# A change to a kernel

A Trainium2 kernel in raw Bass. Each change is traced through the code before it is run; then its result is given, and at the end why.

## The inputs

From the reference program:

~~~python
D_MODEL = 1024
BATCH = 1
SEQ = 256
DEPTH = 1
HEAD_DIM = 64
MIX_WIDTH = D_MODEL
ATTN_HEADS = 6
ATTN_KV_HEADS = 2
ATTN_GROUP = ATTN_HEADS // ATTN_KV_HEADS
ATTN_WIDTH = ATTN_HEADS * HEAD_DIM
ATTN_KV_WIDTH = ATTN_KV_HEADS * HEAD_DIM
WINDOW = 128
BLOCK_Q = 128
N_BUCKETS = 32
MAX_EXACT = N_BUCKETS // 2
MAX_DISTANCE = WINDOW
RWKV_HEADS = 6
RWKV_HEAD_DIM = 64
RWKV_WIDTH = RWKV_HEADS * RWKV_HEAD_DIM
D_DECAY_LORA = 32
D_AAA_LORA = 32
D_MV_LORA = 16
D_GATE_LORA = 64
RWKV_SHIFT_COLS = 3 * RWKV_WIDTH + D_DECAY_LORA + D_AAA_LORA + D_GATE_LORA
MEM_TOKENS = 256
MEM_HEADS = 4
MEM_WIDTH = MIX_WIDTH - ATTN_WIDTH - RWKV_WIDTH
IN_BASE = ATTN_WIDTH + 2 * ATTN_KV_WIDTH + RWKV_SHIFT_COLS + MEM_WIDTH
D_FF = 2816
CONV_WIDTH = 3
EPS = 1e-6
GN_EPS = 64e-5
L2_EPS = 1e-12
MOBA_HEADS = 8
MOBA_HEAD_DIM = 64
MOBA_BLOCK = 256
MOBA_TOPK = 3
MOBA_Q_CHUNK = 64
DIFF_HEADS = 4
DIFF_HEAD_DIM = 64
ATTN_Q_BLOCK = 128
ROPE_THETA = 10000.0
N_GROUPS = 4
EXPERT_TOPK = 2
def setup_inputs(seed=0):
    out = dict(first_inputs(seed))
    for name, value in second_inputs(seed + 1).items():
        if name != "x":
            out[name + "_2"] = value
    return out
def setup_inputs(seed=0):
    import zlib
    import numpy as np
    out = dict(_drawn_inputs(seed))
    spreads = {}
    factors = {'attn_q_norm': 3.748,
     'attn_k_norm': 3.945,
     'attn_sinks': 8.0,
     'rwkv_w2': 2.744,
     'rwkv_k_k': 3.917,
     'rwkv_ln_b': 7.286,
     'mem_norm_g': 5.857,
     'mem_q_norm': 8.0,
     'mem_k_norm': 8.0,
     'conv_b': 3.394,
     'b_ada_2': 3.362,
     'norm1_g_2': 8.0,
     'lambda_q1_2': 8.0,
     'lambda_k1_2': 8.0,
     'lambda_q2_2': 3.106,
     'lambda_k2_2': 7.409,
     'diff_subln_g_2': 8.0,
     'norm2_g_2': 7.447,
     'b_group_2': 8.0,
     'b_expert_2': 22.271,
     'final_g_2': 8.266}
    for name, (base, spread) in spreads.items():
        noise = np.random.default_rng([zlib.crc32(name.encode()), seed]).standard_normal(out[name].shape)
        drawn = base * np.exp(spread * noise) if base else spread * noise
        out[name] = jnp.asarray(drawn.astype(out[name].dtype))
    for name, factor in factors.items():
        out[name] = (out[name] * factor).astype(out[name].dtype)
    return out
~~~

## The kernel

This version passes the check below. Parts that the changes do not touch are left out, as marked.

~~~python
import math
import numpy as np
import concourse.bass as bass
from concourse import mybir
T = 256
D = 1024
NEG = -1.0e30
LAM0 = 0.8 - 0.6 * math.exp(-0.3 * 0)
NSLOT = 32
NE = 32
def const_layout():
    names = [("ident", 128), ("ones", 128), ("cos", 256), ("sin", 256),
# ... lines 13 to 74 left out
SEMS = ["par", "par1", "par2", "x_io", "mem", "cst", "cst2", "bias", "gb", "rt", "done", "go0", "go1", "go2",
        *[f"ring{i}" for i in range(10)],
        "pc", "par_v", "nsc", "nve", "npe", "nhi", "nlo", "ht1", "ft2", "fs_v", "fs_a",
# ... lines 78 to 84 left out
        "hi", "split", "half_mm", "u_z", "u_ev", "u_c", "u_v", "u_s", "a_hi", "a_lo", "dn_mm", "x_ffn", "q_ev", "rot0", "rot1", "rope",
# ... lines 86 to 98 left out
    def wait_ge(self, sem, value):
        if self.seen.get(id(sem), 0) < value:
            self.eng.wait_ge(sem, value)
            self.seen[id(sem)] = value
def block_kernel(nc, A, out):
    from contextlib import ExitStack
    F = mybir.dt.float32
    R = mybir.dt.float32r
# ... lines 107 to 110 left out
    MUL, ADD, SUB, MAX, MIN, EQ = ALU.mult, ALU.add, ALU.subtract, ALU.max, ALU.min, ALU.is_equal
# ... lines 112 to 115 left out
    with ctx:
        s = {n: ctx.enter_context(nc.semaphore("s_" + n)) for n in SEMS}
        def sb(name, off, n, dt=F):
            if off + n > 53208:
                raise ValueError(name)
            return nc.alloc_sbuf_tensor_at(name, [128, n], dt, offset=BASE + 4 * off)[:, :]
        def v(ap, n):
            return ap.rearrange("p (n t) -> p n t", n=n)
        def bc(ap, shape):
            return ap.to_broadcast(shape)
        psum_all = ctx.enter_context(nc.psum_tensor("ps", [128, 4096], F))[:, :]
        psum = [psum_all[:, 512 * i:512 * i + 512] for i in range(8)]
        scratch = nc.dram_tensor("bias_scratch", [6, 384], F, kind="Internal")
        RB, P1 = 12288, 31904
        slot = [sb(f"w{i}", 4096 * i, 4096) for i in range(6)]
        cst = sb("cst", 24576, CA)
        par = sb("par", 27008, 384)
        small = sb("small", 27392, 160)
        modc = sb("modc", 27552, 32)
        mods = sb("mods", 27584, 32)
        RK = sb("rk", 27616, 192)
        gb = [sb("g1b", 27808, 1024)]
        gq = sb("g2q", 28832, 256)
        X = sb("x", 29856, 2048)
        x = X.rearrange("p (b d) -> p b d", b=2)
        cst2 = sb("cst2", P1, CT - CA)
        L2 = sb("lora", P1 + 1664, 384)
        relb = sb("relb", P1 + 2048, 8)
        sink = sb("sink", P1 + 2056, 8)
        lamv = sb("lamv", P1 + 2064, 256)
        lt2 = sb("lt2", P1 + 2320, 128)
        rows = sb("rows", P1 + 2448, 384)
        Eb = sb("eb", P1 + 2832, 384)
        swb = sb("swb", P1 + 3216, 1536)
        swr = sb("swr", P1 + 4752, 1536)
        qk = sb("qk", P1 + 6288, 2048)
        va = sb("va", P1 + 9104, 256)
        vm = sb("vm", P1 + 8336, 512)
        kb = sb("kb", P1 + 8848, 256)
        cat = sb("cat", 41264, 2048)
        P_ = [sb(f"pr{i}", o, 512) for i, o in enumerate((44592, 45216, 45728))]
        PT_ = [sb(f"pt{i}", 46240 + 512 * i, 512) for i in range(2)]
        BT = sb("bt", P1 + 4752, 384)
        KT_ = sb("kt", P1 + 5136, 384)
        yn = [sb(f"yn{i}", P1 + 5520 + 384 * i, 384) for i in range(2)]
        AR = sb("ar", 49312, 1536)
        BK = [sb("bk0", 50848, 768), sb("bk1", 51616, 768)]
        Zf = sb("zf", 50848, 1536)
        cpad = sb("cpad", 52952, 256)
        Xm = sb("xmem", 50848, 2048)
        Xn = sb("xn", P1 + 6288, 2048)
        junk1 = sb("junk1", 49312, 1024)
        bs = cat[:, 768:1536]
        lt = sb("lt", 43312, 256)
        sqb = [sb(f"sq{i}", 43568 + 512 * i, 512) for i in range(2)]
        rs = sb("rs", 44592, 512)
        hT1 = sb("ht1", 45216, 2048)
        mT = sb("mt", 47264, 2048)
        hT_hi, hT_lo = sb("hth", 27808, 2048, R), sb("htl", P1 + 6800, 2048, R)
        slotr = [sb(f"wr{i}", 4096 * i, 4096, R) for i in range(3)]
        w_hi = [sb(f"wh{i}", o, 1024, R) for i, o in enumerate((P1 + 3216, P1 + 4240, P1 + 5264, 41264, 49312, 43568))]
        rqs, rqt, nsink, vmu, yss = (RK[:, o:o + n] for o, n in ((0, 20), (20, 20), (40, 6), (48, 12), (64, 24)))
        pz = sb("pz", RB, 2570)
        sh = sb("sh", RB + 2576, 2560)
        sg = sb("sg", RB + 5136, 768)
        av = sb("av", RB + 5904, 768)
        kk = sb("kk", RB + 6672, 768)
        Lz = sb("lz", RB + 7440, 774)
        kp = sb("kp", RB + 8216, 768)
        E2 = sb("e2", RB + 8984, 768)
        E1 = sb("e1", RB + 9752, 774)
        gg = sb("gg", RB + 10528, 768)
        VT = sb("vt", RB + 11296, 768)
        st_b = sb("st", RB + 12064, 192)
        MK = sb("mk", RB, 3072)
        Mrb = sb("mrb", RB + 3072, 1536)
        MBd = sb("mbd", RB + 4608, 768)
        Moff = sb("moff", RB + 5376, 768)
        XZ = sb("xz", RB + 6144, 1536)
        T1 = sb("t1", RB + 7680, 768)
        rhs_b = sb("rhs", RB + 8448, 384)
        sa_b = sb("sa", RB + 8832, 384)
        ysq = sb("ysq", RB + 9216, 384)
        acc67 = sb("acc67", 51376, 1024)
        acc = [sb(f"acc{i}", o, 512) for i, o in enumerate((43568, 52400, 44080, 47264, 47776, 48288))]
# ... lines 201 to 207 stand in the diff
        xn2 = sb("xn2", 47264, 2048)
        ht2 = sb("ht2", 49312, 2048)
        lacc, spare = slot[1][:, 1536:3584], slot[1][:, 3584:4096]
        Q = [sb(f"q{i}", 36000 + 1024 * i, 1024) for i in range(6)]
        rot = [sb("rot0", 42144, 512), sb("rot1", 49312, 512)]
        GM = sb("gm", 42656, 4096)
        P2 = [sb(f"sd{i}", 46752 + 512 * i, 512) for i in range(3)]
        PT2 = [sb(f"pd{i}", 48288 + 512 * i, 512) for i in range(2)]
        om = [sb(f"om{z}", 49824 + 1024 * z, 1024, R) for z in range(2)]
        OD = sb("od", 51872, 1024)
        mg = GM[:, 0:2048]
        mgr = [sb("mgr0", 46752, 2048, R), sb("mgr1", 42656, 2048, R)]
        sq3 = sb("sq3", 46752, 1024)
        rs3 = sb("rs3", 42144, 512)
        odr = [sb(f"odr{z}", 40096 + 1024 * z, 1024, R) for z in range(2)]
        more = [sb("w6", 36000, 4096), sb("w7", 48816, 4096), sb("w8", P1, 4096), sb("w9", 27808, 4096)]
        o_ = CL["OHB"][0]
        sgl = [cst[0:64, o_ + 256 * i:o_ + 256 * i + 256] for i in range(2)]
        hh = [cst[64:128, o_ + 256 * i:o_ + 256 * i + 256] for i in range(2)]
        gq2 = cst[:, CL["cos"][0]:CL["cos"][0] + 256]
        gt = sb("gt", 40096, 512)
        hts = [sb(f"hts{i}", 40096 + 128 * i, 128) for i in range(2)]
        Pw = sb("pw", 40352, 256)
        junk3 = sb("junk3", 40608, 1024)
        gf8, gf = sb("gf8", 46640, 128), sb("gf", 40608, 1024)
        X2 = sb("x2", 41632, 2048)
        w36, b36 = (cst[:, CL["sin"][0] + o:CL["sin"][0] + o + n] for o, n in ((0, 288), (288, 40)))
        Pl = [sb("pl0", 43680, 256), sb("pl1", 52912, 256)]
        tb = cst[:, o_ + 512:o_ + 648]
        turned_gs = [cst[:, o_ + 656 + 128 * i:o_ + 784 + 128 * i] for i in range(2)]
        nat, sumc, c36 = (cst[:, o_ + o:o_ + o + n] for o, n in ((912, 16), (928, 36), (964, 36)))
        shw = sb("shw", 42144, 288)
        ht3 = sb("ht3", 44704, 2048)
        ost = [sb(f"ost{i}", 44008 + 1024 * i, 1024) for i in range(2)]
        RT = sb("rout", 44008, 640)
        PwT = [sb(f"pwt{i}", 46128 + 256 * i, 256) for i in range(2)]
        xg = [sb(f"xg{i}", 46768 + 1024 * i, 1024) for i in range(2)]
        C = {n: cst[:, o:o + w] for n, (o, w) in CL.items() if o < CA}
        C.update({n: cst2[:, o - CA:o - CA + w] for n, (o, w) in CL.items() if CA <= o < CT})
        ident, ones = C["ident"], C["ones"]
        def sml(o, n):
            return small[:, o:o + n]
        nss, nrr = sml(0, 12), sml(12, 12)
        lam = sml(24, 6)
        st1 = [sml(30 + 8 * i, 8) for i in range(3)]
        st2 = [sml(54 + 6 * i, 6) for i in range(3)]
        Lm, eM = sml(90, 12), sml(102, 6)
        g8, cntf, cnti = sml(108, 1), sml(109, 1), sml(110, 1)
        pk = sml(120, 24)
        gpos, n_par = {}, 0
        for name, cnt in PARAMS:
            gpos[name] = n_par
            n_par += cnt
        n_first = gpos[""]
        def col(name, i=0, n=1):
            return par[:, gpos[name] + i:gpos[name] + i + n]
        plist, plist2 = [], []
        for name, cnt in PARAMS:
            if not name:
                continue
            r0 = gpos[name]
            if name in ("attn_q_norm", "attn_k_norm", "mem_q_norm", "mem_k_norm"):
                for h in range(2):
                    plist.append((rows[r0 % 128:r0 % 128 + 1, 128 * (r0 // 128) + 64 * h:128 * (r0 // 128) + 64 * h + 64], A[name]))
                continue
            flat = A[name]
            if name == "conv_w":
                flat = flat.rearrange("a i (t p) -> (a i t) p", p=128)
            elif name == "rwkv_r_k":
                flat = flat.rearrange("a (t h) d -> (a t) (h d)", h=2)
            else:
                flat = flat.rearrange("a (t p) -> (a t) p", p=128)
            i = 0
            while i < cnt:
                r = r0 + i
                m = min(cnt - i, 128 - r % 128)
                (plist2 if r >= 128 else plist).append((rows[r % 128:r % 128 + m, 128 * (r // 128):128 * (r // 128) + 128], flat[i:i + m, :]))
                i += m
        low_rank = [(L2[0:32, :], A["rwkv_w2"][0, :, :]), (L2[32:64, :], A["rwkv_a2"][0, :, :]), (L2[64:128, :], A["rwkv_g2"][0, :, :])]
        plist2.append((relb[64:96, 0:6], A["rel_bias"]))
# ... lines 288 to 312 left out
        FIRST_PARTS = 12
# ... lines 314 to 351 left out
        def run_columns(a, b):
            got, at = [], 0
            for run, (o, n) in zip(runs, RUNS):
                lo, hi = max(a, at), min(b, at + n)
                if lo < hi:
                    got.append(run[:, lo - at:hi - at])
# ... lines 358 to 377 left out
        def half_w(j):
            k = halves[j][1].shape[1]
            n = halves[j][1].shape[2]
            return [sp_r[j % 3][z][:, 0:k * n].rearrange("p (k n) -> p k n", k=k) for z in range(2)]
# ... lines 382 to 395 left out
        free = {b: [] for b in range(8)}
        kv, ka, kp_ = Count(), Count(), Count()
        def take(q, b):
            for w in free[b]:
                q.wait_ge(*w)
            return psum[b]
        def mm(q, o, l, r, start=True, stop=True):
            return q.eng.matmul(o, l, r, start=start, stop=stop, skip_group_check=True)
# ... lines 404 to 465 left out
        def later_norm_ve(q, n, src, dst):
# ... lines 467 to 473 left out
            for z in range(2):
                sl = slice(512 * z, 512 * z + 512)
# ... lines 476 to 478 left out
        def norm_ve(q, n, src, dst, after=(), hs=(0, 1), order=None):
# ... lines 480 to 507 left out
        def feat_ve(q, n, dst, gcol, sem, parts=None, hs=(0, 1)):
            e = q.eng
            for h in hs:
# ... lines 511 to 515 left out
                if parts is not None:
                    for k in range(0, 8, 4):
                        hi, lo = (v(p, 8)[:, k:k + 4, 128 * h:128 * h + 128] for p in parts)
                        q.wait_ge(s["nhi"], FIRST_PARTS + 4 * (n - 2) + 2 * h + k // 4 + 1)
                        e.tensor_tensor(lo, v(dst, 8)[:, k:k + 4, 128 * h:128 * h + 128], hi.bitcast(F), SUB).then_inc(s["nlo"], 1)
        def hi_sc(q, n, src, parts, sem, per, hs=(0, 1)):
            for h in hs:
                for k in range(0, 8, 4):
                    i = 2 * h + k // 4
                    sl = (slice(None), slice(k, k + 4), slice(128 * h, 128 * h + 128))
# ... lines 526 to 537 left out
        W_HI = {9: 0, 4: 1, 5: 3, 6: 2, ("q", 0): 1, ("q", 1): 5, 0: 4, 1: 0}
# ... lines 539 to 558 left out
        def w_lo_ve(q, w):
            ch, c0 = w_of(w)
            q.wait_ge(s["nhi"], HI_AT[w])
            q.eng.tensor_tensor(whole(ch, c0, True), whole(ch, c0), v(w_hi[W_HI[w]], 8).bitcast(F), SUB).then_inc(s["nlo"], 1)
# ... lines 563 to 568 left out
        def h_lo_ve(q):
            for i in range(4):
                q.wait_ge(s["nhi"], i + 1)
                q.eng.tensor_tensor(piece(hT_lo, i), piece(hT1, i), piece(hT_hi, i).bitcast(F), SUB).then_inc(s["nlo"], 1)
        def split_pe(q, o, w, ks):
            ch, c0 = w_of(w)
            q.wait_ge(s["nlo"], HI_AT[w])
            hi, lo = v(w_hi[W_HI[w]], 8), whole(ch, c0, True)
            for k in ks:
                t = mm3(q, o, [hi[:, k, :], lo[:, k, :]], [v(p, 8)[:, k, :] for p in (hT_hi, hT_lo)], k == 0, k == 7)
# ... lines 579 to 606 left out
        def pair_of(n):
            a, b = PAIRS[n]
            return slice(a, b + 1, b - a)
# ... lines 610 to 951 left out
        def attn_ve(q, g):
            e = q.eng
            u = unit1_at(g)
            if u is not None:
# ... lines 956 to 968 left out
                e.tensor_reduce(st[:, 0:2], v(psum_all[:, 0:1024], 2)[:, :, 0:w], AX.X, MAX, negate=True).then_inc(s["a1_mx"], 1)
# ... lines 970 to 1013 left out
        RKEYS = [("lo", p, i) for p in range(3) for i in range(3)] + [("kk", i) for i in range(3)]
# ... lines 1015 to 1020 left out
        RB_ = {k: (4, 5, 6)[n % 3] for n, k in enumerate(RKEYS) if k[0] in ("lo", "kk")}
# ... lines 1022 to 1045 left out
        LO, HI = slice(0, 64), slice(64, 128)
# ... lines 1047 to 1051 left out
        def twin_banks(a, n):
            return v(psum_all, 8)[:, 4 + 2 * a:6 + 2 * a, 0:n]
        def of_block(ap, c):
            return ap.rearrange("p (z c i) t -> p z c i t", z=2, c=2)[:, :, c, :, :]
        def lora_pe(q, z):
# ... lines 1057 to 1059 left out
            for i in range(3):
                b = RB_["lo", z, i]
# ... lines 1062 to 1070 left out
        def lora_sc(q, z):
            p0, k_, dst, bn = LORA[z]
            for i in range(3):
                q.wait_ge(s["r_mm"], RN["lo", z, i])
                o, b = v3(dst)[:, i, :], rbank("lo", z, i)[:, 0:256]
# ... lines 1076 to 1223 left out
        def rwkv_pe(q):
            q.wait_ge(s["r_AR"], 8)
            for c in range(2):
                for i in range(3):
                    n = 3 * c + i
                    bs_ = [take(q, 4 + 2 * (n % 2) + z) for z in range(2)]
                    for k, cols in ((0, slice(0, 128)), (1, slice(128, 384))):
                        for z in range(2):
                            o = slice(64 * z, 64 * z + 64)
# ... lines 1233 to 1239 left out
            for k in range(4):
                z, c = k // 2, k % 2
                b = take(q, 4 + k)
                o = slice(64 * z, 64 * z + 64)
# ... lines 1244 to 1251 left out
            for z in range(2):
                b = take(q, 4 + z)
                o = slice(64 * z, 64 * z + 64)
# ... lines 1255 to 1318 left out
            def over_state(b, zs, rows, stop):
                for z in zs:
                    o = slice(64 * z, 64 * z + 64)
# ... lines 1322 to 1462 left out
        def rwkv_ve(q):
# ... lines 1464 to 1476 left out
            def gate(c, b):
                q.wait_ge(s["r_mm"], RN["tr", c])
                t = slice(128 * c, 128 * c + 128)
# ... lines 1480 to 1495 left out
            for k in range(4):
                b = psum[4 + k][:, 0:384].rearrange("p (s z t) -> p s z t", s=3, z=2)
                sl = slice(3 * k, 3 * k + 3)
# ... lines 1499 to 1634 left out
                yield
            yield
            for i in (4, 5):
                adagate_ve(q, i, i - 2, i - 3)
                yield
        def weave(lead, other):
            for _ in lead:
                next(other, END)
            for _ in other:
                pass
        def half_done(j):
            if j == 32:
                return s["dn_mm"], 4
            if j < 53:
                return s["half_mm"], j + 1 if j < 32 else j
            if j < 57:
                return s["mg_mm"], 2 * (j - 53) + 2
            return s["o2_mm"], (1, 2, 3, 5)[j - 57]
        def ksplit(j):
            k = halves[j][1].shape[1]
            return slice(0, k // 2), slice(k // 2, k)
        def split_sc(q, j, pieces=(0, 1)):
            if j >= len(halves):
                return
            name, src = halves[j]
            q.wait_ge(*chunks[name].tok)
            q.wait_ge(*(half_done(j - 3) if j > 2 else (s["npe"], 12) if j == 2 else (s["r_n"], 8)))
            for z in pieces:
                ks = ksplit(j)[z]
                q.eng.activation(half_w(j)[0][:, ks, :], src[:, ks, :], ACT.Copy).then_inc(s["hi"], 1)
        def split_ve(q, j, pieces=(0, 1)):
            if j >= len(halves):
                return
            src, w = halves[j][1], half_w(j)
            for z in pieces:
                ks = ksplit(j)[z]
                q.wait_ge(s["hi"], 2 * j + z + 1)
                q.eng.tensor_tensor(w[1][:, ks, :], src[:, ks, :], w[0][:, ks, :].bitcast(F), SUB).then_inc(s["split"], 1)
        def proj3(q, o, w, c0, act_p, k_n, rdy=lambda k: ()):
            for k in range(k_n):
                for sem, n in rdy(k):
                    q.wait_ge(sem, n)
                t = mm3(q, o, [p[:, k, c0:c0 + 128] for p in w], [a[:, k, :] for a in act_p], k == 0, k == k_n - 1)
            return t
        def tokens3(q, o, w, act_p, h, rdy=lambda k: ()):
            for k in range(8):
                for sem, n in rdy(k):
                    q.wait_ge(sem, n)
                t = mm3(q, o, [a[:, k, 128 * h:128 * h + 128] for a in act_p], [p[:, k, :] for p in w], k == 0, k == 7)
            return t
        def fshift_ve(q, n, dst, gcol, shift, parts=None, hs=(0, 1), between=None):
            for h in hs:
                for z in range(2):
                    i = 2 * h + z
                    if z and between is not None:
                        between()
                    if z == 0:
                        q.wait_ge(s["npe"], 4 * n + i + 1)
                        for k in range(4):
                            t = q.eng.tensor_scalar(v(dst, 8)[:, k, 128 * h:128 * h + 128], v(psum[FB[n][i]], 4)[:, k, :],
                                                    gcol[:, k:k + 1], shift[:, k:k + 1], MUL, ADD)
                        t.then_inc(s["fs_v"], 1)
                    if parts is not None:
                        hi, lo = (v(p, 8)[:, 4 * z:4 * z + 4, 128 * h:128 * h + 128] for p in parts)
                        q.wait_ge(s["nhi"], FIRST_PARTS + 4 * (n - 2) + i + 1)
                        q.eng.tensor_tensor(lo, v(dst, 8)[:, 4 * z:4 * z + 4, 128 * h:128 * h + 128], hi.bitcast(F), SUB).then_inc(s["nlo"], 1)
        def fshift_sc(q, n, dst, gcol, shift, parts=None, hs=(0, 1)):
            for h in hs:
                for z in range(2):
                    i = 2 * h + z
                    o = v(dst, 8)[:, 4 * z:4 * z + 4, 128 * h:128 * h + 128]
                    if z == 1:
                        q.wait_ge(s["npe"], 4 * n + i + 1)
                        q.wait_ge(s["md"], n - 2)
                        for k in range(4):
                            t = q.eng.activation(o[:, k, :], v(psum[FB[n][i]], 4)[:, k, :], ACT.Identity,
                                                 scale=gcol[:, 4 + k:5 + k], bias=shift[:, 4 + k:5 + k])
                        t.then_inc(s["fs_a"], 1)
                    if parts is not None:
                        q.wait_ge(s["fs_a" if z else "fs_v"], 2 * (n - 3) + h + 1)
# ... lines 1715 to 1730 stand in the diff
                U, Uc = v(Uz[i % 2], 4), v(Ub[i % 2], 4)
                for z in range(2):
                    j = 2 * i + z
                    split_sc(q, j + 3)
# ... lines 1735 to 1747 stand in the diff
            for i in range(11):
# ... lines 1749 to 1761 stand in the diff
        def ft3(i):
            return s["fs_a" if i % 2 else "fs_v"], i // 2 + 1
        def down_pe(q, between):
            for b in DB:
                take(q, b)
            def part(c, h, z):
                w = [p[:, :, 512 * z:512 * z + 512] for p in half_w(32)] if c == 5 else half_w(22 + 2 * c + z)
                for k in range(4 if c < 5 else 2):
                    n = 4 * c + k
                    t = mm3(q, psum[DB[2 * h + z]], [p[:, n, 128 * h:128 * h + 128] for p in ap_], [p[:, k, :] for p in w], n == 0, n == 21)
                return t
            for c in range(4):
                q.wait_ge(s["a_lo"], 2 * c + 2)
                for z in range(2):
                    q.wait_ge(s["split"], 2 * (22 + 2 * c + z) + 2)
                    part(c, 0, z)
                    part(c, 1, z).then_inc(s["half_mm"], 1)
            q.wait_ge(s["a_lo"], 11)
            for h in range(2):
                for z in range(2):
                    q.wait_ge(s["split"], 2 * (30 + z) + 2)
                    t = part(4, h, z)
                    if h:
                        t.then_inc(s["half_mm"], 1)
                if h:
                    between()
                q.wait_ge(s["split"], 2 * 32 + 2)
                for z in range(2):
                    part(5, h, z).then_inc(s["dn_mm"], 1)
                    free[DB[2 * h + z]] = [(s["x_ffn"], 2 * h + z + 1)]
        def down_sc(q):
            for j in range(25, 33):
                split_sc(q, j)
        def down_ve(q, late_ada):
            for j in range(25, 33):
                split_ve(q, j)
                if j > 25 and j % 2 == 0:
                    next(late_ada)
        def xffn_ve(q, h):
            for z in range(2):
                o = x[:, h, 512 * z:512 * z + 512]
                q.wait_ge(s["dn_mm"], 2 * h + z + 1)
                q.eng.tensor_tensor(o, psum[DB[2 * h + z]], o, ADD).then_inc(s["x_ffn"], 1)
        def mods6_ve(q):
            q.wait_ge(s["ada_sum"], 7)
            q.wait_ge(s["par2"], N_PAR2)
            q.eng.tensor_tensor(modc[:, 16:24], psum[2][:, 0:8], pk[:, 8:16], ADD).then_inc(s["ada"], 1)
        def mods_ve(q):
            q.wait_ge(s["ada_sum"], 6)
            q.eng.tensor_tensor(modc[:, 0:16], psum[7][:, 0:16], col("b_ada_2", 0, 16), ADD).then_inc(s["ada"], 1)
            q.wait_ge(s["ada"], 3)
            q.eng.scalar_tensor_tensor(out=mods[:, 0:8], in0=modc[:, 8:16], scalar=1.0, in1=col("norm1_g_2", 0, 8), op0=ADD, op1=MUL).then_inc(s["md"], 1)
        def mods2_pe(q):
            adapair_pe(q, 8, take(q, 6)[:, 0:8])
            free[6] = [(s["ada"], 5)]
            adaquarters_pe(q, take(q, 7)[:, 0:256])
            free[7] = [(s["ada"], 6)]
        def mods2_ve(q):
            q.wait_ge(s["ada_sum"], 9)
            q.eng.tensor_tensor(modc[:, 24:32], psum[6][:, 0:8], pk[:, 16:24], ADD).then_inc(s["ada"], 1)
            q.wait_ge(s["gb"], 80)
            q.eng.tensor_tensor(gq2, psum[7][:, 0:256], gq, ADD).then_inc(s["ada"], 1)
            q.wait_ge(s["ada"], 5)
            q.eng.scalar_tensor_tensor(out=mods[:, 8:16], in0=modc[:, 24:32], scalar=1.0, in1=pk[:, 0:8], op0=ADD, op1=MUL).then_inc(s["md"], 1)
        GMv = v(GM, 16)
        Qv = [v(t, 4) for t in Q]
        rotv = [v(r, 2) for r in rot]
        UNITS2 = [(f, pr, blk) for f in ("moba", "diff") for pr in range(4) for blk in range(2)]
        NU = len(UNITS2)
        A_AT = [31 + 3 * u if u < 8 else 55 + 5 * (u - 8) // 2 for u in range(NU)]
        ROPES = (2, 3, 4, 5, 6, 7, 8, 9)
        PIECES = range(84)
        SEQ = [(0, 0), (0, 1), (1, 0), (1, 1), (0, 2), (0, 3), (1, 2), (1, 3)] + [(g // 4, g % 4) for g in range(8, 84)]
        NV = [0]
        for f, *_ in UNITS2:
            NV.append(NV[-1] + (2 if f == "moba" else 3))
        VMv, VDv = v(Q[2], 2), v(Q[5], 2)
        omv = [v(p, 4) for p in om]
        ODv = v(OD, 4)
        def unit_at(g):
# ... lines 1842 to 1857 left out
        def proj2_pe(q):
            for g in PIECES:
# ... lines 1860 to 1865 left out
                if h < 20:
# ... lines 1867 to 1871 left out
                    q.wait_ge(s["nlo"], FIRST_PARTS + (5 + part if h < 2 else 8))
                    w, n = half_w(j), part // 2
                    o = b[:, 256 * n:256 * n + 256]
                    for k in range(4 * (part % 2), 4 * (part % 2) + 4):
                        if ORD2[h // 2] in (2, 5):
                            t = mm3(q, o, [a[:, k, 128 * n:128 * n + 128] for a in hp], [p[:, k, :] for p in w], k == 0, k == 7)
                        else:
                            t = mm3(q, o, [p[:, k, 128 * n:128 * n + 128] for p in w], [a[:, k, :] for a in hp], k == 0, k == 7)
# ... lines 1880 to 1965 left out
        def proj2_ve(q, late_ada):
# ... lines 1967 to 1969 left out
            for g in PIECES:
                u = unit_at(g - 1)
                if u is not None:
# ... lines 1973 to 1979 left out
                    e.tensor_reduce(st2[u % 3][:, 0:2], v(psum_all[:, 0:1024], 2)[:, :, 0:w], AX.X, MAX, negate=True).then_inc(s["t_mx"], 1)
                u = unit_at(g - 8)
                if u is not None and UNITS2[u][0] == "moba":
                    kind, pr, blk, nk, w, P = unit2_of(u)
                    sl = (slice(None), pr, slice(128 * blk, 128 * blk + 128))
# ... lines 1985 to 2030 left out
        def merge_pe(q, z, src, ns=range(0, 8, 2)):
            for n in ns:
# ... lines 2033 to 2036 left out
                for h in range(2):
                    t = proj3(q, psum[b][:, 256 * h:256 * h + 256], half_w(j), 128 * (n % 4 + h), src, 4)
# ... lines 2039 to 2066 left out
        def mix_ve(q):
            e = q.eng
            def moba(n):
                q.wait_ge(s["mg_mm"], n // 2 + 1)
                q.wait_ge(s["q_ev"], 20)
                o = slice(256 * n, 256 * n + 512)
# ... lines 2073 to 2089 left out
            for n in range(0, 8, 2):
                o = slice(256 * n, 256 * n + 512)
# ... lines 2092 to 2105 left out
        def out2_pe(q):
            def some(o, j, h, ks):
                w = half_w(j)
# ... lines 2109 to 2364 left out
        def moe_pe(q, table, first):
# ... lines 2366 to 2482 left out
            def combine4(i):
                q.wait_ge(s["m_pw"], 9)
                q.wait_ge(s["m_os"], 4 * NE - 7 + i)
                for n, turn in enumerate(LAST):
                    if n or i:
                        q.wait_ge(s["m_cb"], 14 + 4 * (2 * i + n))
                    for h, j in turn:
                        o = slice(32 * j, 32 * j + 32)
# ... lines 2491 to 2715 left out
        def half_banks(i):
            return psum_all[:, 1024 * i:1024 * i + 1024]
# ... lines 2718 to 2792 left out
        def _(e):
# ... lines 2794 to 2833 left out
            norm_sc(q, 2, x, rdy2, psum_all[:, 2048:3072], (0,))
            split_sc(q, 0)
            hi_sc(q, 2, ht2, hb, "ft2", 1, (0,))
            split_sc(q, 1)
            later_squares_sc(q, 2, x, [(s["x1"], 3), (s["x1"], 4)], psum_all[:, 2048:3072])
            later_root_sc(q, 2)
            hi_sc(q, 2, ht2, hb, "ft2", 1, (1,))
# ... lines 2841 to 2844 left out
            norm_sc(q, 3, x, rdy3, psum_all[:, 3072:4096], (0,))
            split_sc(q, 33)
            split_sc(q, 34, (0,))
            fshift_sc(q, 3, ht2, mods[:, 0:8], modc[:, 0:8], hb, (0,))
            later_squares_sc(q, 3, x, [(s["x_ffn"], 3), (s["x_ffn"], 4)], psum_all[:, 1024:2048])
            split_sc(q, 34, (1,))
            later_root_sc(q, 3)
            fshift_sc(q, 3, ht2, mods[:, 0:8], modc[:, 0:8], hb, (1,))
# ... lines 2853 to 2868 left out
        def _(e):
# ... lines 2870 to 2919 left out
            feat_ve(q, 2, ht2, col("ffn_norm_g", 0, 8), "ft2", hb, (0,))
# ... lines 2921 to 2923 left out
            feat_ve(q, 2, ht2, col("ffn_norm_g", 0, 8), "ft2", hb, (1,))
# ... lines 2925 to 2933 left out
            fshift_ve(q, 3, ht2, mods[:, 0:8], modc[:, 0:8], hb, (0,), lambda: xffn_ve(q, 1))
# ... lines 2935 to 2937 left out
            fshift_ve(q, 3, ht2, mods[:, 0:8], modc[:, 0:8], hb, (1,))
# ... lines 2939 to 3079 left out
~~~

## The check

Each version is built for the chip and then run in the instruction-level simulator with its race detector on. The run must end, and the outputs must be finite and agree with the reference within bounds. A version can fail by a data race, a semaphore race, a deadlock, NaN or inf, wrong values, a read of memory that it has not written, or a refusal by the build. The simulator fills memory that was never written with NaN and refuses most reads of bytes that still belong to an earlier tile. The race detector takes semaphore waits and drains, with what follows from them, as order. Queue order serves between TensorE's matmuls and transposes, except in the row-tile case below; on another engine it does not order a compute instruction's write after an earlier compute instruction's read, whatever the distance. It also counts as data races, when nothing orders them, two engines on one PSUM bank and 32-partition quadrant, reads included; two matmuls from different row tiles of one tiling mode into one bank and quadrant; and two Pool instructions in which different Q7 cores both read or both write the same 16 partitions, the cores being counted from each operand's start partition. A wait on an engine's compute instruction covers its earlier compute instructions. Most reads of SBUF or PSUM bytes last written under another tensor's name are refused, padding included.

## Change 1, to the kernel above

~~~diff
--- before.py
+++ after.py
@@ -201,7 +201,8 @@
         acc += [acc67[:, 0:512], acc67[:, 512:1024]]
         xn1 = sb("xn1", RB + 8192, 2048)
         sp_r = [[sb(f"sp{i}{z}", RB + 4096 * i + 2048 * z, 2048, R) for z in range(2)] for i in range(3)]
-        hb = [sb(f"hb{z}", P1 + 2048 * z, 2048, R) for z in range(2)]
+        hb_pair = sb("hb", P1, 4096, R)
+        hb = [hb_pair[:, 2048 * z:2048 * z + 2048] for z in range(2)]
         ab = [sb(f"ab{z}", 36000 + 5632 * z, 5632, R) for z in range(2)]
         Uz = [sb(f"uz{i}", 47264 + 1032 * i, 1032) for i in range(2)]
         Ub = [sb(f"ub{i}", 49328 + 1024 * i, 1024) for i in range(2)]
@@ -1715,16 +1716,24 @@
                         q.eng.activation(v(parts[0], 8)[:, 4 * z:4 * z + 4, 128 * h:128 * h + 128], o, ACT.Copy).then_inc(s["nhi"], 1)
         hp = [v(p, 8) for p in hb]
         ap_ = [v(p, 22) for p in ab]
-        UBANK = [(4 + j) % 8 for j in range(22)]
+        UBANK = [(4 + 2 * j) % 8 for j in range(22)]
+        def up_sums(j):
+            return v(psum_all[:, 512 * UBANK[j]:512 * UBANK[j] + 1024], 2)
+        hp_pair = hb_pair.rearrange("p (z k n) -> p k z n", z=2, k=8)
         DB = [2, 3, 4, 5]
         def up_pe(q):
             for j in range(22):
                 q.wait_ge(s["split"], 2 * j + 2)
-                b = take(q, UBANK[j])
+                hi, lo = half_w(j)
                 for h in range(2):
-                    t = proj3(q, b[:, 256 * h:256 * h + 256], half_w(j), 128 * h, hp, 8, lambda k: [(s["nlo"], FIRST_PARTS + 3 + k // 4)])
+                    b = take(q, UBANK[j] + h)
+                    c = slice(128 * h, 128 * h + 128)
+                    for k in range(8):
+                        q.wait_ge(s["nlo"], FIRST_PARTS + 3 + k // 4)
+                        mm(q, v(b, 2), hi[:, k, c], hp_pair[:, k, :, :], k == 0, False)
+                        t = mm(q, b[:, 0:256], lo[:, k, c], hp[0][:, k, :], False, k == 7)
+                    free[UBANK[j] + h] = [(s["u_v"], 11 * (j // 2) + j % 2 + 1)]
                 t.then_inc(s["half_mm"], 1)
-                free[UBANK[j]] = [(s["u_ev"], j + 1)]
         def up_sc(q):
             e = q.eng
             for i in range(11):
@@ -1735,13 +1744,13 @@
                     q.wait_ge(s["half_mm"], j + 1)
                     q.wait_ge(s["u_z"], 2)
                     q.wait_ge(s["a_lo"], i - 1)
-                    e.activation(U[:, 2 * z:2 * z + 2, 2:258], v(psum[UBANK[j]], 2), ACT.Copy).then_inc(s["u_ev"], 1)
+                    e.activation(U[:, 2 * z:2 * z + 2, 2:258], up_sums(j)[:, :, 0:256], ACT.Copy).then_inc(s["u_ev"], 1)
                 for n, g in enumerate((2 * i, 2 * i + 1, 22 + 2 * i, 23 + 2 * i)):
-                    q.wait_ge(s["u_ev"], 2 * i + n // 2 + 1)
+                    q.wait_ge(s["u_v"], 11 * i + n // 2 + 1)
                     e.activation(Uc[:, n, :], U[:, n, 2:258], ACT.Identity, scale=col("conv_w", 88 + g), bias=col("conv_b", g)).then_inc(s["u_c"], 1)
-                q.wait_ge(s["u_v"], 9 * i + 4)
+                q.wait_ge(s["u_v"], 11 * i + 6)
                 e.activation(Uc[:, 0:2, :], Uc[:, 0:2, :], ACT.Silu).then_inc(s["u_s"], 1)
-                q.wait_ge(s["u_v"], 9 * i + 9)
+                q.wait_ge(s["u_v"], 11 * i + 11)
                 e.activation(ap_[0][:, 2 * i:2 * i + 2, :], Uc[:, 0:2, :], ACT.Copy).then_inc(s["a_hi"], 1)
         def up_ve(q):
             e = q.eng
@@ -1749,13 +1758,16 @@
                 U, Uc = v(Uz[i % 2], 4), v(Ub[i % 2], 4)
                 for z in range(2):
                     split_ve(q, 2 * i + z + 3)
+                    q.wait_ge(s["u_ev"], 2 * i + z + 1)
+                    o = U[:, 2 * z:2 * z + 2, 2:258]
+                    e.tensor_tensor(o, up_sums(2 * i + z)[:, :, 256:512], o, ADD).then_inc(s["u_v"], 1)
                 for n, g in enumerate((2 * i, 2 * i + 1, 22 + 2 * i, 23 + 2 * i)):
                     q.wait_ge(s["u_c"], 4 * i + n + 1)
                     e.scalar_tensor_tensor(out=Uc[:, n, :], in0=U[:, n, 1:257], scalar=col("conv_w", 44 + g), in1=Uc[:, n, :], op0=MUL, op1=ADD).then_inc(s["u_v"], 1)
-                    q.wait_ge(s["u_v"], 9 * i + 2 * n + 1)
+                    q.wait_ge(s["u_v"], 11 * i + 2 * n + 3)
                     e.scalar_tensor_tensor(out=Uc[:, n, :], in0=U[:, n, 0:256], scalar=col("conv_w", g), in1=Uc[:, n, :], op0=MUL, op1=ADD).then_inc(s["u_v"], 1)
                 q.wait_ge(s["u_s"], i + 1)
-                q.wait_ge(s["u_v"], 9 * i + 8)
+                q.wait_ge(s["u_v"], 11 * i + 10)
                 e.tensor_tensor(Uc[:, 0:2, :], Uc[:, 0:2, :], Uc[:, 2:4, :], MUL).then_inc(s["u_v"], 1)
                 q.wait_ge(s["a_hi"], i + 1)
                 e.tensor_tensor(ap_[1][:, 2 * i:2 * i + 2, :], Uc[:, 0:2, :], ap_[0][:, 2 * i:2 * i + 2, :].bitcast(F), SUB).then_inc(s["a_lo"], 1)
~~~

### Trace

**Step 1. The hunks.**
- `hb0`, `hb1` (P1 and P1+2048, 2048 fp32r each) become one tensor `hb` of 4096 at P1; `hb` is now two slices.
- `UBANK` becomes a pair start; `up_sums(j)` views two banks; `hp_pair` views both halves of `hb_pair`.
- `up_pe`: two banks per weight half, one for each h, hi weights against 512 moving columns, lo weights against 256; `free` now names `u_v`.
- `up_sc`: copies columns 0:256 of two banks; `u_v` thresholds move from 9 to 11 per trip.
- `up_ve`: two added PSUM+SBUF adds per trip; thresholds follow.

**Step 2. Bytes and names of `hb`.** The old pair covered P1..P1+4095, and the new tensor covers the same span. Writers are `hi_sc`, `feat_ve`, `fshift_sc` and `fshift_ve`, all through the `hb` argument, so the bytes are written under the new name. `hp = [v(p, 8) for p in hb]` works on slices. In `"p (z k n) -> p k z n"` with z=2, k=8, n is 256. Element (k, z, n) sits at 2048z + 256k + n, which is `hp[z][:, k, n]`. The view agrees.

**Step 3. The matmuls.** Does the split sum still hold all three products? For k=0..7, `mm(q, v(b, 2), hi[:, k, c], hp_pair[:, k, :, :], k == 0, False)` puts hi·hi in columns 0:256 and hi·lo in 256:512. The next line adds lo·hi onto 0:256. All of hi·hi, hi·lo and lo·hi are present once the two column halves are added. The output is 512 fp32, exactly one 2 KiB bank, and the moving operand is 512 wide, the limit in the Trainium skill's TensorE page. `part` already streams 512 columns of the same dtype.

Flags: the start matmul at k=0 covers the whole bank, so all bits are cleared and then set for 512 columns. The following lo matmul has start False and adds. No second start touches that bank, because h=1 uses bank+1. Columns 256:512 never see a stop flag. The Trainium skill's PSUM page gives `last_mm` no observable effect, and `mm` passes `skip_group_check=True`. That holds.

**Step 4. Banks by hand.** `UBANK`: j=0 → 4, 1 → 6, 2 → 0, 3 → 2, 4 → 4, ..., 20 → 4, 21 → 6. The slice for start 6 ends at 3072+1024 = 4096, in bounds. Bank reuse is at distance four halves. At j=4, `take` waits for the entry left by j=0: `11*(0//2)+0+1` = 1. At j=5: 2. At j=6 (from j=2): 12. At j=21 (from j=17): 88+1+1 = 90.

Vector increments of trip i: adds at 11i+1 and 11i+2, eight taps at 11i+3..11i+10, product at 11i+11. So `11*(j//2) + j%2 + 1` is exactly the add that reads pair j. Does that release also cover the Scalar read? The add sits behind `q.wait_ge(s["u_ev"], 2 * i + z + 1)`, so the Scalar copy of j is complete before it. Both readers precede the rewrite.

**Step 5. Collisions within a pair.** Could Scalar and Vector read one bank together? Scalar reads pair j after `half_mm` j+1, the increment on the last matmul of h=1; matmuls complete in program order, so h=0 is covered. Vector reads pair j only after `u_ev` j+1. While Vector adds j=0 from banks 4,5, Scalar may read j=1 in 6,7, and TensorE may write 0..3. These are disjoint.

**Step 6. First trip against norm 2.** Scalar uses `psum_all[:, 2048:3072]`, banks 4 and 5, as norm scratch, and j=0 now takes both at once. The first matmul waits `nlo` ≥ 12+3 = 15. That value comes from the h=1 subtraction, which waits on `nhi` from `hi_sc(... (1,))`, issued after `later_squares_sc`. A wait on an engine's compute instruction covers its earlier compute instructions, so the scratch writes are over. Transposed features are read by `feat_ve` in left-out lines 511 to 515, above the subtraction loop; `take` also consults whatever `free` holds.

**Step 7. The added Vector add.** `e.tensor_tensor(o, up_sums(2 * i + z)[:, :, 256:512], o, ADD)` has one PSUM input, one SBUF input and an SBUF output, all fp32 from partition 0, [128, 2, 256]. The Trainium skill allows one PSUM tensor input. In-place addressing is identical for source and destination. Is U written before? Scalar's copy writes `U[:, 2z:2z+2, 2:258]`, and `u_ev` covers it.

**Step 8. Consumers of U.** `u_c` for n=0,1 waits 11i+1, for n=2,3 waits 11i+2: the add for z=0 and z=1 respectively. The Vector tap then waits `u_c` 4i+n+1, which follows its own add, so the read-after-write on Vector is ordered by semaphores rather than by queue. The second tap waits 11i+2n+3: n=0 → 11i+3, n=3 → 11i+9, each the first tap's count. Silu waits 11i+6, the last tap of n=1 (2+4). The product waits 11i+10, the `a_hi` copy 11i+11. Every constant matches at i=0, 5 (55+...) and 10 (110+...; total 121).

**Step 9. Reuse of U across trips.** Scalar writes `Uz[i % 2]` after `a_lo` ≥ i-1, the end of Vector's trip i-2, including its adds and taps. For i=2 that is `a_lo` 1, trip 0. Scalar's own earlier reads were awaited by Vector via `u_c`. Ordered.

**Step 10. Deadlock.** Scalar order at i: split(2i+3), copy 2i, split(2i+4), copy 2i+1, then the scale ops. Vector: low split 2i+3, add 2i, low split 2i+4, add 2i+1, taps. Add 2i needs copy 2i, which needs `half_mm` 2i+1. PE half 2i needs split 2i, produced at Vector's slot for half 2i-3, and banks from half 2i-4; both lie earlier. `split_sc(j+3)` needs `half_mm` j+1, earlier still. Every wait points backwards; the last trip simply feeds splits 23 and 24.

**Step 11. After the loop.** `down_pe` takes banks 2..5: 2,3 wait `u_v` 101 (j=19), 4,5 wait 111 (j=20); all are reached at 121. Norm 3 scratches banks 6,7 for h=0, last read by Vector at j=21. That norm works on x after `x_ffn`, which follows `dn_mm`, which follows `a_lo` 11, later than the adds. The readiness list `rdy3` is in left-out lines, as are the ada matmuls into banks 7 and 2. Those using `take` follow the new `free`; any hard-coded `u_ev` or `u_v` wait there cannot be seen.

**Step 12. Weighing.** No printed line leaves a fault: operands are legal, sums complete and counts consistent. The riskiest new access is Vector's read of columns 256:512 against PE's rewrite four halves later; `free[UBANK[j] + h] = [(s["u_v"], 11 * (j // 2) + j % 2 + 1)]` closes it. The remaining doubt is unseen users of the banks or of `u_v`. The forecast is a pass.

Verdict before the run: it passes the check (chance of passing: 82 in 100).

### Result

The version passed the check. It also gave the right result on a Trainium2 chip.

## Why change 1 passed

A near version read memory that it had not written, or went out of bounds:

~~~text
RuntimeError: Attempt to read data for sbuf tensor hbp_150 (id: 107) accessed memory that's potentially conflicting with
  - hb0_148 (line 121, 
~~~

From that version to this one:

~~~diff
--- before.py
+++ after.py
@@ -202,6 +202,6 @@
         xn1 = sb("xn1", RB + 8192, 2048)
         sp_r = [[sb(f"sp{i}{z}", RB + 4096 * i + 2048 * z, 2048, R) for z in range(2)] for i in range(3)]
-        hb = [sb(f"hb{z}", P1 + 2048 * z, 2048, R) for z in range(2)]
-        hb_pair = sb("hbp", P1, 4096, R)
+        hb_pair = sb("hb", P1, 4096, R)
+        hb = [hb_pair[:, 2048 * z:2048 * z + 2048] for z in range(2)]
         ab = [sb(f"ab{z}", 36000 + 5632 * z, 5632, R) for z in range(2)]
         Uz = [sb(f"uz{i}", 47264 + 1032 * i, 1032) for i in range(2)]
~~~

The easiest place to break was the new operand `hp_pair[:, k, :, :]`, which reads the hi and lo halves of the features in one matmul. The writers reach those bytes through `hb`, the matmul through `hb_pair`. In this version `hb_pair = sb("hb", P1, 4096, R)` is the only allocation for these features, and `hb = [hb_pair[:, 2048 * z:2048 * z + 2048] for z in range(2)]` only slices it, so writes and reads carry one tensor's name.

The near version kept `sb(f"hb{z}", P1 + 2048 * z, 2048, R)` for the writers and laid `sb("hbp", P1, 4096, R)` over the same bytes for the reader. Its message names exactly that pair: a read of `hbp_150` conflicts with `hb0_148`. The rule is the check's own: most reads of bytes last written under another tensor's name are refused. The addresses were the same in both versions.

The rest holds by counts. Each bank gets one `k == 0` start over 512 columns. The Vector add waits for `u_ev`, and `free[UBANK[j] + h]` names that add, so the bank is rewritten only after both the Scalar copy and the Vector add have read it.

The trace in hindsight. Step 2 decided it: the writers go through the `hb` argument, so the bytes are written under the new name, the point on which the near version failed. Steps 3, 4 and 8 close the sums, bank release and counts; recounted, 11 increments per trip and 121 in all agree. Step 10 holds too: `split_ve(q, 2 * i + z + 3)` runs split j+3 at slot j, so half 2i's split stands at Vector's slot for half 2i-3. Steps 6 and 11 leaned on left-out lines (511 to 515, `rdy3`, the ada matmuls); the pass settles those doubts for the check.

To carry over. When a change adds a wider view over buffers that other code writes, check that writers and reader slice one allocation; most reads through a second allocation at the same address, of bytes last written through the first, are refused by this check even where the bytes agree.
